# A change to a kernel

A Trainium2 kernel in raw Bass. Each change is traced through the code before it is run; then its result is given, and at the end why.

## The inputs

From the reference program:

~~~python
D_MODEL = 1024
BATCH = 1
SEQ = 256
DEPTH = 2
CTX_LEN = 256
GRID_W = 64
NORM_EPS = 1e-6
ML_HEADS = 4
ML_DK = 256
ML_DV = 256
ML_W = ML_HEADS * ML_DV
ML_CHUNK = 128
DA_HEADS = 8
DA_DH = 64
DA_DV = 2 * DA_DH
DA_QK_W = DA_HEADS * 2 * DA_DH
DA_V_W = DA_HEADS * DA_DV
Q_BLOCK = 128
ROPE_BASE = 10000.0
FN_GROUPS = 4
FN_GC = 256
FN_W = FN_GROUPS * FN_GC
N_BRANCH = 3
D_FF = -(-8 * D_MODEL // (3 * 256)) * 256
IN_SPLITS = (ML_DK * ML_HEADS, ML_DK * ML_HEADS, ML_W, ML_W, 4 * ML_HEADS,
             DA_QK_W, DA_QK_W, DA_V_W, FN_W, N_BRANCH * D_MODEL)
D_IN = sum(IN_SPLITS)
DEPTH_2 = 1
MIX_WIDTH = D_MODEL
HG_WIDTH = MIX_WIDTH // 2
HG_HEADS = 4
HG_DK = HG_WIDTH // HG_HEADS
HG_CHUNK = 64
S5_WIDTH = MIX_WIDTH - HG_WIDTH
S5_GROUP = 16
S5_GROUPS = S5_WIDTH // S5_GROUP
S5_STATE = 64
IN_WIDTH = 4 * HG_WIDTH + S5_WIDTH
PEER_HEADS = 8
PEER_NKEYS = 128
PEER_EXPERTS = PEER_NKEYS * PEER_NKEYS
PEER_TOPK = 16
PEER_QDIM = 256
PEER_HALF = PEER_QDIM // 2
def setup_inputs(seed=0):
    out = dict(first_inputs(seed))
    for name, value in second_inputs(seed + 1).items():
        if name != "x":
            out[name + "_2"] = value
    return out
def setup_inputs(seed=0):
    import zlib
    import numpy as np
    out = dict(_drawn_inputs(seed))
    spreads = {}
    factors = {'norm_g': 4.022,
     'ml_head_g': 8.0,
     'da_lam': 6.959,
     'da_head_g': 8.0,
     'ada_b_2': 5.743,
     'norm_mix_w_2': 8.0,
     'norm_ffn_w_2': 49.148,
     'hg_lower_bounds_2': 8.0,
     'hg_gnorm_w_2': 24.313,
     's5_a_re_2': 64.0,
     's5_a_im_2': 26.696,
     's5_log_dt_2': 31.848,
     's5_b_re_2': 36.52,
     's5_b_im_2': 37.2,
     's5_c_re_2': 38.416,
     's5_c_im_2': 31.856,
     's5_glu_w_2': 6.065,
     's5_glu_b_2': 64.0,
     'final_norm_w_2': 8.389}
    for name, (base, spread) in spreads.items():
        noise = np.random.default_rng([zlib.crc32(name.encode()), seed]).standard_normal(out[name].shape)
        drawn = base * np.exp(spread * noise) if base else spread * noise
        out[name] = __import__('jax').numpy.asarray(drawn.astype(out[name].dtype))
    for name, factor in factors.items():
        out[name] = (out[name] * factor).astype(out[name].dtype)
    return out
~~~

## The kernel

This version passes the check below. Parts that the changes do not touch are left out, as marked.

~~~python
import math
from contextlib import ExitStack, contextmanager
from itertools import chain
import numpy as np
import concourse.bass as bass
from concourse import mybir
F32 = mybir.dt.float32
U32 = mybir.dt.uint32
I32 = mybir.dt.int32
ALU = mybir.AluOpType
ACT = mybir.ActivationFunctionType
AX = mybir.AxisListType
P = 128
D = 1024
KT = D // P
NCTX, NLAT = 256, 256
T = NCTX + NLAT
DEPTH = 2
EPS = 1e-6
CHUNK = 256
SLOTS = 4
BANKS = 8
ML_HEADS, ML_D = 4, 256
DA_HEADS, DA_DH = 8, 64
FN_GROUPS, FN_C = 4, 256
D_FF = -(-8 * D // (3 * 256)) * 256
COL_Q, COL_K, COL_V, COL_O, COL_GATE = 0, 1024, 2048, 3072, 4096
COL_DAQ = COL_GATE + 4 * ML_HEADS
COL_DAK, COL_DAV = COL_DAQ + 1024, COL_DAQ + 2048
COL_FN = COL_DAV + 1024
COL_MERGE = COL_FN + 1024
ML_COLUMNS, DA_COLUMNS, FN_COLUMNS = (COL_K, COL_Q, COL_O, COL_V), (COL_DAQ, COL_DAK, COL_DAV), (COL_FN,)
# ... lines 33 to 36 left out
S5_CHUNKS = NLAT // S5_STEP
PEER_H, PEER_K, PEER_N = 8, 16, 128
PEER_SLOTS = PEER_H * PEER_K
# ... lines 40 to 46 stand in the diff
VEC = {}
def _pack_columns():
    at = 0
    for name, width in (("c", 24), ("b_ada", 2 * 48), ("norm_g", 2 * 2 * KT), ("ml_head_g", 2 * KT), ("da_head_g", 2 * KT),
# ... lines 51 to 66 left out
class Chain:
    def __init__(self, engine, semaphore):
        self.engine, self.semaphore, self.n = engine, semaphore, 0
    def mark(self, instruction):
        instruction.then_inc(self.semaphore, 1)
        self.n += 1
        return self.n
    def wait(self, n=None):
        self.engine.wait_ge(self.semaphore, self.n if n is None else n)
    def __call__(self, instruction):
        self.mark(instruction)
        self.wait()
class Core:
    def __init__(self, nc, ctx):
        self.nc = nc
        def sb(name, shape, dtype=F32):
            return ctx.enter_context(nc.sbuf_tensor(name, shape, dtype))
        self.cst = sb("constants_sb", [P, N_CST])
        self.vec = sb("vectors_sb", [P, N_VEC])
        self.x = sb("stream", [P, KT, T])
        self.h = sb("normed", [P, KT, T])
        self.big = sb("branches", [P, 3 * KT, T])
        self.mg = sb("merged", [P, KT, T])
        self.ring = sb("weight_ring", [P, SLOTS, KT, CHUNK])
# ... lines 91 to 97 stand in the diff
        self.work = sb("work", [P, 15360])
        self.first_product = sb("first_product", [P, 2, NCTX])
        self.psum = ctx.enter_context(nc.psum_tensor("banks", [P, BANKS, 512], F32))
        self.banks = [self.psum[:, i, :] for i in range(BANKS)]
# ... lines 102 to 105 left out
        self.product = sem("product")
        self.drained = sem("drained")
        self.vec_done = sem("vec_done")
        self.act_done = sem("act_done")
        self.pool_done = sem("pool_done")
        self.vec_out = sem("vec_out")
        self.act_out = sem("act_out")
# ... lines 113 to 116 left out
        self.turned = sem("turned")
# ... lines 118 to 120 left out
        self.powers = sem("powers")
        self.ranked = sem("ranked")
        self.copied = sem("copied")
        self.cleared = sem("cleared")
        self.merged = sem("merged")
        self.averaged = sem("averaged")
        self.inverted = sem("inverted")
        self.rooted = sem("rooted")
        self.scaled = sem("scaled")
        self.moved = sem("moved")
        self.carried = sem("carried")
        self.paired = sem("paired")
# ... lines 133 to 155 left out
        self.conditioned = sem("conditioned")
        self.lambdas_loaded = sem("lambdas_loaded")
        self.stream_loaded = [sem(f"stream_loaded{i}") for i in range(2)]
        self.chunk_loaded = [sem(f"chunk_loaded{i}") for i in range(START_TILES * P // CHUNK)]
# ... lines 160 to 247 left out
    def constant(self, name):
        at, width = CST[name]
        return self.cst[:, at:at + width]
    def vector(self, name, lo=0, hi=None):
        at, width = VEC[name]
        return self.vec[:, at + lo:at + (width if hi is None else hi)]
# ... lines 254 to 272 left out
def rows(w):
# ... lines 274 to 277 left out
def fetch(c, engine, loads, wait_free=None):
# ... lines 279 to 286 left out
class Modulation:
    def __init__(self, c, a, parts, rows=(), at=ADA_AT, group=ADA_GROUP, n_rows=3, spare=None):
        self.c, self.a, self.asked = c, a, rows
        self.groups = [(which, t0, min(group, hi - t0), conditions)
                       for which, lo, hi, conditions in parts for t0 in range(lo, hi, group)]
        self.parts = parts
        if rows:
            c.rows_n += 1
        self.turn = c.rows_n
        self.before = c.ada_used_n
# ... lines 297 to 300 left out
        self.rows = c.work[:, at:at + n_rows * D].rearrange("p (a d) -> p a d", d=D)
# ... lines 302 to 309 left out
    def gpsimd(self, pool):
        c = self.c
        if self.asked:
            lo, hi = self.asked
            pool.dma_start(self.rows[:, lo:hi, :], self.a["condition_rows"][lo:hi].partition_broadcast(P)
                           ).then_inc(c.rows_loaded, 16)
        for i, (which, t0, nt, _) in enumerate(self.groups):
            n = self.before + i
            if n >= ADA_SLOTS:
                pool.wait_ge(c.ada_used, n - ADA_SLOTS + 1)
            pool.dma_start(self.slots[n % ADA_SLOTS][:, 0:nt, :], self.a["ada_turned"][which, :, t0:t0 + nt, :]
                           ).then_inc(c.ada_loaded[n % ADA_SLOTS], 16)
    def scalar(self, act):
        c = self.c
        if self.asked:
            lo, hi = self.asked
            act.wait_ge(c.rows_loaded, 16 * self.turn)
            act.activation(self.rows[:, lo:hi, :], self.rows[:, lo:hi, :], ACT.Silu).then_inc(c.rows_ready, 1)
    def vector(self, dve, chain):
        for _ in self.tiles(dve):
            pass
    def tiles(self, dve):
        c = self.c
        dve.wait_ge(c.rows_ready, self.turn)
        n = self.summed
        for i, (which, t0, nt, conditions) in enumerate(self.groups):
# ... lines 336 to 338 left out
            for t in range(nt):
                for condition in conditions:
# ... lines 341 to 344 left out
                    last = dve.tensor_tensor_reduce(out=out, in0=slot[:, t, :], in1=self.rows[:, row, :], scale=1.0,
                                                    scalar=0.0, op0=ALU.mult, op1=ALU.add,
                                                    accum_out=c.mods[which][:, t0 + t, condition:condition + 1])
# ... lines 348 to 350 left out
            dve.sem_inc(c.ada_used, 1)
            if i == len(self.groups) - 1:
                for which, lo, hi, conditions in self.parts:
                    name, base = (("b_ada", 48 * which) if which < 2 else ("ada_b_2", 0))
                    for condition in conditions:
                        out = c.mods[which][:, lo:hi, condition]
                        dve.tensor_tensor(out, out, c.vector(name, base + lo, base + hi), ALU.add).then_inc(c.ada_summed, 1)
# ... lines 358 to 482 stand in the diff
    lo = 0 if full else NCTX
    n = T - lo
    first = lo // NCTX
    tiles = [t for t in range(4) if t * P >= lo]
    streams = range(first, 2)
    H, PAIRS, FG = ML_HEADS, DA_HEADS // 2, FN_GROUPS
    had = list(c.ahead_n)
    def at(lo_, *shape):
        view = c.work[:, lo_:lo_ + math.prod(shape)]
# ... lines 492 to 509 left out
    headg, stats = at(COL_AT + 80, KT), at(COL_AT + 88, 2 * len(tiles), 8)
    assert COL_AT + 88 + 64 < 15360
    eps = at(COL_AT + 152, 1)
    scratch = c.mg[:].rearrange("p k t -> p (k t)")
# ... lines 514 to 519 stand in the diff
    q, k = ([at(HALF * i + which * 2 * T, 2, T) for i in range(2)] for which in range(2))
    v = [at(HALF * i + 4 * T, 4, 2 * P) for i in range(2)]
    rot = at(6 * T, 2, NLAT)
    pr, aw = at(A_AT, 4, T), at(A_AT + 4 * T, 2, T)
    sq, rs = (at(A_AT + (6 + i) * T, T) for i in range(2))
    aT = [c.mg[:, 4 * half:4 * half + 4, :] for half in range(2)]
# ... lines 526 to 550 left out
    def jobs_to_end_of(piece):
        kind, turn, i = pieces[piece]
# ... lines 553 to 557 left out
    def column(piece):
        kind, turn, i = pieces[piece]
# ... lines 560 to 580 left out
    def da_steps():
        for pair in range(PAIRS):
            for number in range(DA_JOBS):
                item = (pair * per_pair + number) if full else (pair * per_pair + number // 2 if number % 2 == 0 else None)
                if pair + 1 < PAIRS:
                    yield item, "da", pair + 1, number
                elif full:
# ... lines 588 to 590 left out
        for extra in range(3):
            yield items + extra, None, 0, 0
    with c.stage() as block:
# ... lines 594 to 599 stand in the diff
            for piece in range(SLOTS, len(pieces)):
                if piece == 6:
                    sp.wait_ge(c.gate_lowered, 1)
                    sp.dma_start(a["rows"][:, 0:2], out_rows[0:H, 0:2]).then_inc(c.gate_stored, 16)
                    sp.wait_ge(c.gate_stored, 16)
                    rows_of(0)
                    rows_of(1)
                if piece in (10, 14):
                    head = piece // 4
                    sp.wait_ge(c.ml_shifted, 8 * (head - 1))
                    rows_of(head)
                sp.wait_ge(c.product, jobs_to_end_of(piece - SLOTS))
                col = column(piece)
                sp.dma_start(c.ring[:, piece % SLOTS], w_in[:, :, col:col + CHUNK]).then_inc(c.loaded[piece % SLOTS], 16)
            fetch(c, sp, following, lambda s: sp.wait_ge(c.product, jobs_to_end_of(len(pieces) - SLOTS + s)))
        @block.tensor
        def _(pe):
# ... lines 617 to 650 left out
            def gate_turn():
                pe.wait_ge(c.gate_lowered, 1)
                pe.wait_ge(c.gate_raised, 1)
                for x, source in enumerate((g, e)):
                    for d in range(2):
                        for j in range(4):
                            col = 32 * x + (4 * d + j) * H
# ... lines 658 to 712 left out
                    last = pe.matmul(proj_bank(tile)[:, half * NLAT:(half + 1) * NLAT], c.constant("turn"),
                                     x[pair % 2][:, half, NCTX:T], start=True, stop=True)
# ... lines 715 to 728 left out
            def turn(i):
                if not 0 <= i < items:
                    return
                pe.wait_ge(c.da_mixed, i + 1)
                pe.wait_ge(c.da_spread, i)
                summed = len([x for x in range(i) if ends_half(x - 2)])
                if summed:
                    pe.wait_ge(c.da_averaged, summed)
                for j in range(keys(i) // P):
                    last = pe.transpose(c.banks[4][:, j * P:(j + 1) * P], aw[:, i % 2, j * P:(j + 1) * P], c.constant("ident"))
                last.then_inc(c.da_turned, 1)
# ... lines 740 to 833 left out
        @block.scalar
        def _(act):
            def gate_inputs():
                act.wait_ge(c.gate_product, 1)
                for j in range(4):
                    act.activation(gates[0:H, j, :], c.banks[0][32 * j:32 * j + H, :], ACT.Identity,
                                   bias=c.vector("gate_b", layer, layer + 1)[32 * j:32 * j + H]).then_inc(c.gate_in, 1)
            def gate_logs():
                act.wait_ge(c.gate_folded, 1)
# ... lines 843 to 848 stand in the diff
            def open_gate(head, half):
                tile = head * ML_JOBS + 4 + half
                act.wait_ge(c.product, tile + 1)
                if head >= 2:
                    act.wait_ge(c.ml_placed, (head - 1) * len(tiles))
                act.activation(ml_o[head % 2][:, half, lo:T], proj_bank(tile)[:, lo:T], ACT.Sigmoid).then_inc(c.opened, 1)
            def raise_(head, j):
                for d in range(2):
                    a0, a1 = reach(d, j)
                    act.wait_ge(c.ml_shifted, 8 * head + 2 * j + d + 1)
                    act.activation(A[d][:, j, a0:a1], A[d][:, j, a0:a1], ACT.Exp).then_inc(c.ml_raised, 1)
# ... lines 860 to 865 left out
            def ml_level(head, x):
# ... lines 867 to 870 left out
                act.activation(hs[done % 2], hs[done % 2], ACT.Copy, scale=stat[:, done % 2, 6:7]).then_inc(c.ml_leveled, 1)
            def powers(i):
# ... lines 873 to 875 left out
                for x in range(2):
                    u = (2 * i + x) % 4
                    act.activation(pr[:, u, 0:keys(i)], c.banks[u][:, 0:keys(i)], ACT.Exp, bias=stats[:, i % per_pair, x:x + 1],
                                   scale=DA_DH ** -0.5, accum_out=stats[:, i % per_pair, 2 + x:3 + x]).then_inc(c.da_exp, 1)
            def spread(i):
                pair, half, t = place_of(i)
                act.wait_ge(c.da_turned, i + 1)
                act.activation(aT[half][:, 0:keys(i) // P, t * P:(t + 1) * P],
                               c.banks[4][:, 0:keys(i)].rearrange("p (j t) -> p j t", t=P), ACT.Copy).then_inc(c.da_spread, 1)
            def square(i):
                act.wait_ge(c.da_out, i // per_half + 1)
                act.activation(sq[:, lo:T], c.banks[5][:, 0:n], ACT.Square).then_inc(c.da_squared, 1)
            def root(i):
# ... lines 889 to 891 left out
                act.activation(rs[:, lo:T], c.banks[4][:, 0:n], ACT.Ln, scale=1.0 / P, bias=eps).then_inc(c.da_averaged, 1)
                act.wait_ge(c.da_averaged, i // per_half + 1)
                act.activation(rs[:, lo:T], rs[:, lo:T], ACT.Exp, scale=-0.5).then_inc(c.da_rooted, 1)
            def fn_spread(group):
                for x, s in enumerate(streams):
                    act.wait_ge(c.fn_turned, len(streams) * group + x + 1)
# ... lines 898 to 900 left out
                    turned = c.banks[2 * (group % 2) + s].rearrange("p (h n) -> p h n", h=2)
                    act.activation(by_part[group % 2][:, :, 0, s, :], turned[:, :, 0:EVEN], ACT.Copy).then_inc(c.fn_spread, 1)
                    act.activation(by_part[group % 2][:, :, 1, s, 1:ODD + 1], turned[:, :, EVEN:FN_C], ACT.Copy).then_inc(c.fn_spread, 1)
            def fn_lift(group):
                act.wait_ge(c.fn_even, group + 1)
# ... lines 906 to 911 stand in the diff
            open_gate(0, 0)
            open_gate(0, 1)
            for head in range(H):
                for step in range(ML_JOBS):
                    if step < 4:
                        raise_(head, step)
                    if head + 1 < H and step in (5, 6):
                        open_gate(head + 1, step - 5)
                    x = step - OUT_STEP - 1
                    if 0 <= x < len(tiles):
# ... lines 922 to 941 left out
        @block.vector
        def _(dve):
            chain = Chain(dve, c.vec_done)
            def gate_apart():
                dve.memset(wg_apart, 0.0).then_inc(c.gate_cleared, 1)
                dve.wait_ge(c.gate_cleared, 1)
# ... lines 948 to 953 stand in the diff
                for d in range(2):
                    f = gates[0:H, 2 * d + 1, :]
                    chain(dve.tensor_scalar(e[0:H, d], f, -1.0, None, ALU.mult))
                    chain(dve.tensor_tensor(e[0:H, d], e[0:H, d], f, ALU.min))
                dve.sem_inc(c.gate_folded, 1)
            def gate_sums():
                dve.wait_ge(c.gate_logged, 2)
                for d in range(2):
                    chain(dve.scalar_tensor_tensor(logf[0:H, d], gates[0:H, 2 * d + 1, :], 0.0, e[0:H, d], ALU.min, ALU.subtract))
                ones = c.constant("ones")[0:H, 0:1]
# ... lines 964 to 970 left out
            def gate_maxima():
# ... lines 972 to 978 left out
                dve.sem_inc(c.gate_lowered, 1)
            def gate_columns():
# ... lines 981 to 983 left out
                dve.sem_inc(c.gate_copied, 1)
            def ml_copy(head, number):
# ... lines 986 to 991 left out
                elif number < 4:
                    dve.tensor_copy(ml_q[buf][:, number - 2, lo:T], proj_bank(tile)[:, lo:T]).then_inc(c.copied, 1)
                else:
                    dve.tensor_copy(ml_v[buf][:, number - 6, 0:ML_D], proj_bank(tile)[:, 0:ML_D]).then_inc(c.copied, 1)
            def shift(head, j):
                if j == 0:
                    dve.wait_ge(c.ml_rows[head % 2], 16 * (head // 2 + 1))
                    if head:
                        dve.wait_ge(c.ml_out, head * len(tiles))
# ... lines 1001 to 1004 left out
            def mix(head, j):
# ... lines 1006 to 1010 left out
                chain.wait()
# ... lines 1012 to 1017 left out
            def join(head, x):
                done, t = head * len(tiles) + x, tiles[x]
                its, out = stat[:, done % 2], hs[done % 2]
                both = [c.banks[2 + 2 * (done % 2) + d] for d in range(2)]
# ... lines 1022 to 1063 left out
            def rope(pair, which, x):
# ... lines 1065 to 1068 left out
                dve.tensor_tensor(rot[:, 1], proj_bank(tile)[:, NLAT:2 * NLAT], c.constant("sin"), ALU.mult).then_inc(c.copied, 1)
# ... lines 1070 to 1072 left out
                chain.wait()
                for half in range(2):
                    chain.mark(dve.tensor_tensor(x[:, half, NCTX:T], x[:, half, NCTX:T], rot[:, half], ALU.add))
                chain.wait()
                if which == TURN_K:
                    dve.sem_inc(c.da_roped, 1)
            def maxima(i):
# ... lines 1080 to 1083 left out
                dve.tensor_scalar(its[:, 0:2], its[:, 6:8], -(DA_DH ** -0.5), None, ALU.mult).then_inc(c.da_max, 1)
            def combine(i):
# ... lines 1086 to 1093 left out
                dve.scalar_tensor_tensor(aw[:, i % 2, 0:w], p0, its[:, 4:5], p1, ALU.mult, ALU.subtract).then_inc(c.da_mixed, 1)
            def scale(i):
# ... lines 1096 to 1105 left out
            def fn_place(group):
# ... lines 1107 to 1111 left out
                inner = slice(1, ODD + 1)
                ahead, back = slice(0, EVEN), slice(NLAT - 1, EVEN - 1, -1)
# ... lines 1114 to 1117 left out
                dve.scalar_tensor_tensor(high[:, :, back], x[:, :, inner], plus, y[:, :, inner], ALU.mult, ALU.subtract
                                         ).then_inc(c.fn_placed, 1)
                dve.wait_ge(c.fn_placed, 4 * (group + 1))
                dve.tensor_copy(high[0:1, :, back], high[0:1, :, inner])
# ... lines 1122 to 1128 stand in the diff
                    gate_sums()
                if number == 4:
                    gate_maxima()
# ... lines 1132 to 1179 left out
class Spread:
    def __init__(self, modulations):
        self.modulations = modulations
    def gpsimd(self, pool):
        for its in self.modulations:
            its.gpsimd(pool)
    def scalar(self, act):
        for its in self.modulations:
            its.scalar(act)
    def tiles(self, dve):
        for its in self.modulations:
            yield from its.tiles(dve)
def tail_of_all(c, a, w_in, besides, following):
    parts = [(0, NCTX, 0), (NCTX, T, 1)]
    wide = len(parts)
    mod, mod_next = c.mods[0], c.mods[1]
    weight_sums = c.work[:, 0:4096].rearrange("p (b s k m) -> p b s k m", b=2, s=4, k=KT // 2)
    token_sums = c.work[:, SUMS_AT:SUMS_AT + 4096].rearrange("p (s k t) -> p s k t", s=4, k=KT // 2)
    GATE_AT = SUMS_AT + 4096
    gates = [c.work[:, GATE_AT + i * 2 * T:GATE_AT + (i + 1) * 2 * T] for i in range(2)]
    mean, rstd = (c.work[:, GATE_AT + i * T:GATE_AT + (i + 1) * T] for i in range(2))
# ... lines 1201 to 1209 left out
    WAVE = 6
# ... lines 1211 to 1217 left out
    for kind, i, chunk in merges:
# ... lines 1219 to 1227 left out
    W_UP = W_OUT + NC
# ... lines 1229 to 1246 left out
        kind, i, _ = folded[n]
# ... lines 1248 to 1251 left out
        kind, i, chunk = folded[n]
# ... lines 1253 to 1263 left out
    with c.stage() as block:
        @block.sync
        def _(sp):
            down = [(s, chunk, cut) for s, (chunk, _, _) in enumerate(down_steps) for cut in range(len(cuts))]
            def chunk_of(weight, col0, chunk, k0=0, nk=KT):
                return weight[:, k0:k0 + nk, col0 + chunk * CHUNK:col0 + (chunk + 1) * CHUNK]
            def wait_used(n):
                if n < NC:
                    sp.wait_ge(c.product, 2 * (n + 1))
                elif n < W_OUT:
                    sp.wait_ge(c.folded_product, 4 * (n - NC + 1))
                elif n < W_UP:
                    sp.wait_ge(c.product, P_OUT + 2 * (step_of(out_steps, n - W_OUT, wide - 1) + 1))
                elif n < W_UP + WAVE // 2:
                    sp.wait_ge(c.product, P_UP + 2 * (n - W_UP + 1))
                elif n < W_DOWN:
                    sp.wait_ge(c.folded_product, 4 * (n - weight_of(len(merges)) + len(merges) + 1))
                else:
                    s, _, cut = down[n - W_DOWN]
                    if cut == len(cuts) - 1:
                        sp.wait_ge(c.product, P_DOWN + 2 * (s + 1))
                    else:
                        sp.wait_ge(c.slot_used, s * (len(cuts) - 1) + cut + 1)
            sources = [chunk_of(w_in, COL_MERGE + i * D, chunk) if kind == "gate" else chunk_of(branch_w[i], 0, chunk)
                       for kind, i, chunk in merges]
            sources += [chunk_of(w_out, 0, chunk) for chunk in range(NC)] + [chunk_of(w_up, 0, chunk) for chunk in range(NF)]
            sources += [chunk_of(w_down, 0, chunk, *cuts[cut]) for _, chunk, cut in down]
            for n, source in enumerate(sources, NC):
                if n >= SLOTS:
                    wait_used(n - SLOTS)
                sp.dma_start(c.ring[:, n % SLOTS, 0:source.shape[1], :], source).then_inc(c.loaded[n % SLOTS], 16)
            n_all = NC + len(sources)
            fetch(c, sp, following, lambda s: wait_used(max(n for n in range(n_all) if n % SLOTS == s)))
        @block.tensor
        def _(pe):
# ... lines 1299 to 1363 left out
            held = {}
# ... lines 1365 to 1380 left out
            held = [weights(W_UP + chunk) for chunk in range(WAVE // 2)]
# ... lines 1382 to 1416 left out
        def _(dve):
            chain = Chain(dve, c.vec_done)
            conditioning = besides.tiles(dve)
            def condition(n_tiles):
# ... lines 1421 to 1496 left out
            def scale(p, done):
# ... lines 1498 to 1607 left out
        def _(pool):
            besides.gpsimd(pool)
def latent_tail(c, a, w_in, besides, following):
    layer = 1
    mod, mod_next = c.mods[1], c.mods[2]
    lat = slice(NCTX, T)
    gate, = c.carve((KT, T))
    mean, rstd, both = (c.work[:, i * T:(i + 1) * T] for i in range(3))
# ... lines 1616 to 1622 left out
    WAVE = 6
# ... lines 1624 to 1634 left out
    def chunk_of(weight, col0, chunk, k0=0, nk=KT):
        return weight[:, k0:k0 + nk, col0 + chunk * CHUNK:col0 + (chunk + 1) * CHUNK]
    with c.stage() as block:
# ... lines 1638 to 1677 left out
        def _(pe):
# ... lines 1679 to 1742 left out
            held = [weights() for _ in range(WAVE // 2)]
# ... lines 1744 to 1776 left out
        def _(dve):
# ... lines 1778 to 1783 left out
            def scale(done, by):
# ... lines 1785 to 1810 left out
            for j in range(NF):
                dve.wait_ge(c.cleared, 3 * KT + j + 1)
                dve.wait_ge(c.product, P_UP + NF + j + 1)
                out = ffn[:, j, lat]
                dve.tensor_tensor(out, bank(B_UP + NF + j)[:, 0:NLAT], out, ALU.mult).then_inc(c.drained, 1)
# ... lines 1816 to 1826 left out
            dve.tensor_tensor(both[:, lat], both[:, lat], mean[:, lat], ALU.mult).then_inc(c.inverted, 1)
            scale(2, both)
        @block.scalar
        def _(act):
            def shift(first, of, tile, which):
                for k in range(KT):
                    act.wait_ge(c.scaled, first + k + 1)
                    out = c.h[:, k, lat]
                    act.activation(out, out, ACT.Identity, bias=of[:, tile + k, which:which + 1]).then_inc(c.moved, 1)
            for i in range(3):
                besides[i].scalar(act)
                for t in range(KT):
                    if i == 1:
                        act.wait_ge(c.drained, t + 1)
                    elif i == 2:
                        act.wait_ge(c.merged, t + 1)
                    act.wait_ge(c.product, 2 * KT * i + t + 1)
                    act.activation(gate[:, t, lat], bank(t)[:, 0:NLAT], ACT.Sigmoid).then_inc(c.cleared, 1)
            for t in range(KT):
                act.wait_ge(c.drained, D_OUT + t + 1)
                act.activation(c.h[:, t, lat], c.x[:, t, lat], ACT.Square).then_inc(c.squared, 1)
            act.wait_ge(c.inverted, 1)
            act.activation(rstd[:, lat], mean[:, lat], ACT.Sqrt).then_inc(c.rooted, 1)
            shift(0, mod, 3 * KT, 1)
            besides[3].scalar(act)
            for j in range(NF):
                act.wait_ge(c.product, P_UP + j + 1)
                act.activation(ffn[:, j, lat], bank(B_UP + j)[:, 0:NLAT], ACT.Silu).then_inc(c.cleared, 1)
            for t in range(KT):
                act.wait_ge(c.drained, D_DOWN + t + 1)
                its = c.x[:, t, lat]
                act.activation(c.h[:, t, lat], its, ACT.Square).then_inc(c.squared, 1)
                act.activation(c.mg[:, t, lat], its, ACT.Square, scale=c.vector("final_g", t, t + 1)).then_inc(c.squared, 1)
            act.wait_ge(c.inverted, 2)
            act.activation(both[:, lat], both[:, lat], ACT.Sqrt).then_inc(c.rooted, 1)
            act.activation(mean[:, lat], mean[:, lat], ACT.Sqrt).then_inc(c.rooted, 1)
            shift(KT, mod_next, 0, 0)
        @block.gpsimd
        def _(pool):
            for i in range(4):
                if i == 3:
                    pool.wait_ge(c.merged, 2 * KT)
                besides[i].gpsimd(pool)
# ... lines 1870 to 1877 stand in the diff
    besides = [TablePart(s5.outputs, s5.load), TablePart(s5.rows),
               TablePart(lambda dve, chain: (s5.tables(dve, chain), s5.inputs(dve, chain))),
               Modulation(c, a, [(2, 0, 48, one)], rows=(2, 3), at=3 * T)]
    for layer in range(DEPTH):
        c.mod = c.mods[layer]
# ... lines 1883 to 1889 stand in the diff
                 head_loads(rows(a["w_in_2"][0]), (4 * HG_W, 4 * HG_W + CHUNK, HG_W, HG_W + CHUNK), 0))
        if full:
            tail_of_all(c, a, w_in, between, after)
        else:
            latent_tail(c, a, w_in, besides, after)
class S5Weights:
# ... lines 1896 to 1905 left out
        self.wide = [c.work[:, at + i * 512:at + (i + 1) * 512] for i in range(18)]
        self.scratch = [c.work[:, at + i * 1024:at + (i + 1) * 1024] for i in range(2)]
# ... lines 1908 to 1922 left out
        for part in parts:
# ... lines 1924 to 2008 left out
    def rows(self, dve, chain):
# ... lines 2010 to 2040 left out
        for _ in range(2):
# ... lines 2042 to 2063 left out
    def scalar(self, act):
        pass
    def gpsimd(self, pool):
        if self.load:
            self.load(pool)
def mixer(c, a, s5, following):
    w_in, glu, w_out = rows(a["w_in_2"][0]), rows(a["s5_glu_w_2"][0]), rows(a["w_out_2"][0])
# ... lines 2071 to 2075 left out
    def flat(at, n):
# ... lines 2077 to 2098 left out
    mean, rstd = flat(0, NLAT), flat(NLAT, NLAT)
# ... lines 2100 to 2105 left out
        part = slice(32 * strip, 32 * strip + 32)
# ... lines 2107 to 2116 left out
        def _(sp):
            sp.dma_start(bt, a["s5_bt"].rearrange("r p i n -> p r i n")).then_inc(c.side_loaded, 16)
            loads = ([w_in[:, :, col + s * CHUNK:col + (s + 1) * CHUNK] for col in (0, 2 * HG_W, 3 * HG_W) for s in range(2)]
                     + [glu[:, :, s * CHUNK:(s + 1) * CHUNK] for s in range(2)]
                     + [w_out[:, :, s * CHUNK:(s + 1) * CHUNK] for s in range(D // CHUNK)])
            for i, source in enumerate(loads, SLOTS):
                sp.wait_ge(c.product, FREED[i - SLOTS])
                sp.dma_start(c.ring[:, i % SLOTS, 0:source.shape[1], :], source).then_inc(c.loaded[i % SLOTS], 16)
            fetch(c, sp, following, lambda s: sp.wait_ge(c.out_product, 2 * s + 2))
        @block.gpsimd
        def _(pool):
            pool.wait_ge(c.scored, HALF - R + 1)
            pool.memset(at, 0.0).then_inc(c.at_cleared, 1)
            pool.wait_ge(c.powers, 4)
            for tile in range(4):
                pool.wait_ge(c.merged, tile + 1)
                pool.tensor_tensor(out_s5[:, tile], y[:, tile], gate[:, tile], ALU.mult).then_inc(c.gated, 1)
# ... lines 2134 to 2371 left out
                chain.mark(dve.scalar_tensor_tensor(its, c.constant("ident"), c.vector("s5_d", quarter, quarter + 1), its,
                                                    ALU.mult, ALU.add))
# ... lines 2374 to 2503 left out
def peer(c, a, out_rows):
    H, K, S = PEER_H, PEER_K, PEER_SLOTS
# ... lines 2506 to 2536 left out
    class Search:
        def __init__(self, dve, unit):
            self.dve, self.unit, self.n = dve, unit, IN_SEARCH * unit + IN_HALVES
        def mark(self, instruction):
            instruction.then_inc(c.searched, 1)
            self.n += 1
            return self.n
        def wait(self, n=None):
            self.dve.wait_ge(c.searched, self.n if n is None else n)
# ... lines 2546 to 2624 left out
    with c.stage() as block:
        units = [(u, u // H) for u in range(2 * H)]
        @block.gpsimd
        def _(pool):
            for e in range(2 * H * K):
                if e % K == 0:
                    pool.wait_ge(c.ranked, e // K + 1)
                if e >= R:
                    pool.wait_ge(c.product, e - R + 1)
                elif e >= R // 2:
                    pool.wait_ge(c.queried, e - R // 2 + 1)
                pool.indirect_dma_start(
                    out=fetched[e % R], out_offset=None, in_=a["experts"],
                    in_offset=bass.IndirectOffsetOnAxis(ap=experts_u[:, e:e + 1], axis=0)
                ).then_inc(c.gathered[e % R], 16)
        @block.vector
        def _(dve):
            def body(u, t):
                parts = [iter(())] * 2
# ... lines 2644 to 2662 left out
            def ending(t):
# ... lines 2664 to 2679 left out
                def scaled():
# ... lines 2681 to 2835 left out
        def _(sp):
            sp.dma_start(keys, a["keys"]).then_inc(c.side_loaded, 16)
            for i, head in enumerate(PEER_LATE):
                sp.dma_start(late_slots[i], wq[:, :, head * CHUNK:(head + 1) * CHUNK]).then_inc(c.late_loaded[i], 16)
            for t in range(2):
                sp.wait_ge(c.copied, 6 * t + 6)
                sp.dma_start(out_rows[t * P:(t + 1) * P, :], tokens[:, t, :]).then_inc(c.stored, 16)
            sp.wait_ge(c.stored, 32)
def second_block(c, a, s5, out):
    c.mod = c.mods[2]
# ... lines 2846 to 2885 left out
def pack_constants():
# ... lines 2887 to 2895 left out
    turn = np.zeros((P, P))
# ... lines 2897 to 2903 left out
    r, col = np.repeat(np.arange(NLAT // 64, dtype=np.float32), 64), np.tile(np.arange(64, dtype=np.float32), NLAT // 64)
# ... lines 2905 to 2925 left out
def pack_inputs(x):
# ... lines 2927 to 2935 left out
    wide = np.stack([x["w_ada"][0], x["w_ada"][1], x["ada_w_2"][0]])
# ... lines 2937 to 2942 left out
    for part, (bn, cn) in enumerate((("s5_b_re_2", "s5_c_re_2"), ("s5_b_im_2", "s5_c_im_2"))):
# ... lines 2944 to 2956 left out
def kernel(**inputs):
# ... lines 2958 to 2962 left out
    a["rows"] = nc.dram_tensor("rows", (ML_HEADS, 4, T), F32, kind="Internal").ap()
# ... lines 2964 to 2968 left out
~~~

## The check

Each version is built for the chip and then run in the instruction-level simulator with its race detector on. The run must end, and the outputs must be finite and agree with the reference within bounds. A version can fail by a data race, a semaphore race, a deadlock, NaN or inf, wrong values, a read of memory that it has not written, or a refusal by the build. The simulator fills memory that was never written with NaN and refuses most reads of bytes that still belong to an earlier tile.

## Change 1, to the kernel above

~~~diff
--- before.py
+++ after.py
@@ -40,7 +40,7 @@
 PEER_RING = 8
 PEER_EARLY, PEER_LATE, PEER_ROWS_UNIT = (0, 1, 2, 3), (4, 5, 6, 7), 5
 ADA_FIRST = 2 * KT
-START_TILES = 10
+START_TILES = ADA_FIRST
 ADA_SLOTS, ADA_GROUP = 2, 3
 ADA_AT = KT * T
 SUMS_AT, SPARE_AT, ADA_BESIDE_AT = 4096, 10240, 11264
@@ -91,7 +91,6 @@
         self.mods = [sb(f"modulation{i}", [P, 48, 2]) for i in range(3)]
         self.mod = self.mods[0]
         self.modA = sb("norm_scales", [P, 2, KT])
-        self.cond = sb("condition", [P, 3, KT])
         self.lam = sb("lambda", [P, 16])
         self.s5_kept = sb("s5_kept", [P, 3, S5_TILES])
         self.hg_bounds = sb("hg_bounds", [P, 6, 4])
@@ -358,125 +357,130 @@
                         n += 1
                 dve.wait_ge(c.ada_summed, n)
             yield
-def start(c, a, parts, following):
+def start(c, a, following):
     conditions, streams = (0, 1), ((0, NCTX), (NCTX, T))
-    PE_TILES = START_TILES
-    chunks = PE_TILES * P // CHUNK
+    chunks = START_TILES * P // CHUNK
+    tiles = CHUNK // P
     flat = c.big[:].rearrange("p k t -> p (k t)")
-    held = [flat[:, i * KT * CHUNK:(i + 1) * KT * CHUNK].rearrange("p (k n) -> p k n", k=KT) for i in range(chunks)]
-    scratch, lambdas = c.work[:, 0:DA_DH], c.work[:, DA_DH:DA_DH + 2 * 4 * DA_DH]
+    held = [flat[:, i * KT * CHUNK:(i + 1) * KT * CHUNK].rearrange("p (k n) -> p k n", k=KT) for i in range(6)]
+    held += [c.mg[:, 4 * i:4 * i + 4, :].rearrange("p k t -> p (k t)").rearrange("p (k n) -> p k n", k=KT) for i in range(2)]
+    wide = c.work[:, 0:KT * 32].rearrange("p (k m) -> p k m", k=KT)
+    pick = c.work[:, 512:514]
     mean, rstd = c.work[:, 1024:1024 + T], c.work[:, 1536:1536 + T]
-    rows_out = c.work[:, 2048:2048 + PE_TILES * P]
+    partial = c.work[:, 2048:2048 + chunks * CHUNK].rearrange("p (i n) -> p i n", i=chunks)
     early = CST["upper"][0]
-    MEAN, LAMBDAS, MOD = 1, 2, 3
-    BY_ACT = 6
+    PICK, MEAN, SCALES = 1, 2, 3
+    BY_ACT = 7
+    first_tile = [((chunks // 2 + i) % chunks) * tiles for i in range(chunks)]
     with c.stage() as block:
         @block.sync
         def _(sp):
             sp.dma_start(c.vec[:], a["vectors"]).then_inc(c.side_loaded, 16)
             sp.dma_start(c.cst[:, 0:early], a["constants"][:, 0:early]).then_inc(c.side_loaded, 16)
-            sp.dma_start(held[0], a["w_ada_first"][0]).then_inc(c.chunk_loaded[0], 16)
             for half in range(2):
                 part = slice(half * KT // 2, (half + 1) * KT // 2)
                 sp.dma_start(c.x[:, part], a["residual"][:, part]).then_inc(c.stream_loaded[half], 16)
-            sp.dma_start(lambdas, a["lambdas"]).then_inc(c.lambdas_loaded, 16)
-            for i in range(1, chunks):
-                sp.dma_start(held[i], a["w_ada_first"][i]).then_inc(c.chunk_loaded[i], 16)
+            for i in range(chunks):
+                sp.dma_start(held[i], a["w_ada_first"][first_tile[i] // tiles]).then_inc(c.chunk_loaded[i], 16)
             fetch(c, sp, following[0:1])
             sp.dma_start(c.cst[:, early:], a["constants"][:, early:]).then_inc(c.constants_loaded, 16)
             for s in range(1, SLOTS):
                 sp.dma_start(c.ring[:, s], following[s]).then_inc(c.ahead[s], 16)
                 c.ahead_n[s] += 1
-        @block.gpsimd
-        def _(pool):
-            for part in parts:
-                part.gpsimd(pool)
         @block.tensor
         def _(pe):
-            pe.wait_ge(c.conditioned, 1)
-            def chunk(i):
-                pe.wait_ge(c.chunk_loaded[i], 16)
-                for k in range(KT):
-                    last = pe.matmul(c.banks[i][0:2, 0:CHUNK], c.cond[:, 0:2, k], held[i][:, k, :], start=k == 0, stop=k == KT - 1)
-                last.then_inc(c.product, 1)
-            chunk(0)
             pe.wait_ge(c.side_loaded, 32)
             for k in range(KT):
                 pe.wait_ge(c.squared, k + 1)
                 last = pe.matmul(c.banks[7][:], c.constant("ones"), c.h[:, k, :], start=k == 0, stop=k == KT - 1)
             last.then_inc(c.pe_out, 1)
-            for i in range(1, chunks):
+            def chunk(i):
+                pe.wait_ge(c.chunk_loaded[i], 16)
+                if i >= 4:
+                    pe.wait_ge(c.drained, i - 3)
+                for step in range(2):
+                    for group in range(4):
+                        last = pe.matmul(c.banks[i % 4][32 * group:32 * group + 32, 0:CHUNK], wide[:, 2 * group + step, :],
+                                         held[i][:, 2 * group + step, :], start=step == 0, stop=step == 1)
+                last.then_inc(c.product, 1)
+            def turn(i):
+                pe.wait_ge(c.drained, i + 1)
+                for j in range(tiles):
+                    tile = first_tile[i] + j
+                    last = pe.matmul(c.banks[6][:, tile * 2:(tile + 1) * 2], partial[:, i, j * P:(j + 1) * P], pick,
+                                     start=True, stop=True)
+                last.then_inc(c.turned, 1)
+            pe.wait_ge(c.conditioned, 1)
+            pe.wait_ge(c.vec_out, PICK)
+            for i in range(chunks):
                 chunk(i)
-            for tile in range(PE_TILES):
-                if tile % 2 == 0:
-                    pe.wait_ge(c.drained, tile // 2 + 1)
-                last = pe.transpose(c.banks[6][:, tile * 2:(tile + 1) * 2], rows_out[0:2, tile * P:(tile + 1) * P],
-                                    c.constant("ident")[0:2, 0:2])
-            last.then_inc(c.turned, 1)
+                if i in (chunks // 2, chunks - 1):
+                    turn(i - 1)
+                elif i:
+                    turn(i - 1)
+            turn(chunks - 1)
         @block.scalar
         def _(act):
             act.wait_ge(c.side_loaded, 32)
-            act.activation(c.cond[:], c.vector("c").rearrange("p (a k) -> p a k", a=3), ACT.Silu).then_inc(c.conditioned, 1)
-            parts[0].scalar(act)
+            act.wait_ge(c.cleared, 1)
+            act.activation(wide[:, :, 0:2].rearrange("p k a -> p a k"), c.vector("c", 0, 2 * KT).rearrange("p (a k) -> p a k", a=2),
+                           ACT.Silu).then_inc(c.conditioned, 1)
             for k in range(KT):
                 act.wait_ge(c.stream_loaded[k // (KT // 2)], 16)
                 act.activation(c.h[:, k, :], c.x[:, k, :], ACT.Square).then_inc(c.squared, 1)
+            def copy(i):
+                act.wait_ge(c.product, i + 1)
+                act.activation(partial[:, i, :], c.banks[i % 4][:, 0:CHUNK], ACT.Copy).then_inc(c.drained, 1)
+            for i in range(chunks // 2):
+                copy(i)
             act.wait_ge(c.vec_out, MEAN)
             act.activation(rstd, mean, ACT.Sqrt).then_inc(c.rooted, 1)
-            for i in range(chunks):
-                act.wait_ge(c.product, i + 1)
-                act.activation(rows_out[0:2, i * CHUNK:(i + 1) * CHUNK], c.banks[i][0:2, 0:CHUNK], ACT.Copy).then_inc(c.drained, 1)
-            act.wait_ge(c.vec_out, LAMBDAS)
-            act.activation(c.lam[:, 8:12], c.lam[:, 0:4], ACT.Exp).then_inc(c.act_out, 1)
-            act.wait_ge(c.vec_out, MOD)
-            for k in range(BY_ACT):
-                part = c.h[:, k, slice(*streams[0])]
-                act.activation(part, part, ACT.Identity, bias=c.mod[:, k, 0:1], scale=c.modA[:, 0, k:k + 1])
+            for i in range(chunks // 2, chunks):
+                copy(i)
+            for n in range(BY_ACT):
+                k, condition = n // 2, n % 2
+                act.wait_ge(c.merged, condition + 1)
+                act.wait_ge(c.scaled, n + 1)
+                part = c.h[:, k, slice(*streams[condition])]
+                act.activation(part, part, ACT.Identity, bias=c.mod[:, k, condition:condition + 1])
         @block.vector
         def _(dve):
             chain = Chain(dve, c.vec_done)
+            dve.memset(wide, 0.0).then_inc(c.cleared, 1)
             dve.wait_ge(c.side_loaded, 32)
-            parts[0].vector(dve, chain)
+            groups = c.constant("ident").rearrange("p (g m) -> p m g", m=32)
+            chain(dve.tensor_reduce(pick, groups[:, 0:2, :], AX.X, ALU.add))
+            dve.sem_inc(c.vec_out, 1)
             dve.wait_ge(c.pe_out, 1)
             chain(dve.tensor_scalar(mean, c.banks[7][:], 1.0 / D, EPS, ALU.mult, ALU.add))
             chain(dve.reciprocal(mean, mean))
             dve.sem_inc(c.vec_out, 1)
-            dve.wait_ge(c.lambdas_loaded, 16)
-            lq = lambdas.rearrange("p (l a d) -> p l a d", l=DEPTH, a=4)
-            for layer in range(DEPTH):
-                for pair in range(2):
-                    col = 2 * layer + pair
-                    chain(dve.tensor_tensor(scratch, lq[:, layer, 2 * pair, :], lq[:, layer, 2 * pair + 1, :], ALU.mult))
-                    chain(dve.reduce_sum(c.lam[:, col:col + 1], scratch, AX.X))
-            dve.sem_inc(c.vec_out, 1)
-            parts[1].vector(dve, chain)
-            dve.wait_ge(c.rooted, 1)
-            for k in range(KT):
-                chain.mark(dve.tensor_tensor(c.h[:, k, :], c.x[:, k, :], rstd, ALU.mult))
-            chain.wait()
-            dve.wait_ge(c.act_out, 1)
-            for layer in range(DEPTH):
-                init = 0.8 - 0.6 * math.exp(-0.3 * layer)
-                e = c.lam[:, 8 + 2 * layer:10 + 2 * layer]
-                chain(dve.tensor_tensor(c.lam[:, 12 + layer:13 + layer], e[:, 0:1], e[:, 1:2], ALU.subtract))
-                chain(dve.tensor_scalar(c.lam[:, 14 + layer:15 + layer], c.lam[:, 12 + layer:13 + layer], init, None, ALU.add))
-            dve.wait_ge(c.turned, 1)
-            turned = c.banks[6][:, 0:2 * PE_TILES].rearrange("p (t a) -> p t a", a=2)
+            turned = c.banks[6][:, 0:2 * START_TILES].rearrange("p (t a) -> p t a", a=2)
+            dve.wait_ge(c.turned, chunks // 2)
             for condition in conditions:
-                chain.mark(dve.tensor_tensor(c.mod[:, 0:PE_TILES, condition], turned[:, :, condition], c.vector("b_ada", 0, PE_TILES),
-                                             ALU.add))
+                chain.mark(dve.tensor_tensor(c.mod[:, KT:2 * KT, condition], turned[:, KT:2 * KT, condition],
+                                             c.vector("b_ada", KT, 2 * KT), ALU.add))
             chain.wait()
             for condition in conditions:
                 chain.mark(dve.scalar_tensor_tensor(c.modA[:, condition, :], c.mod[:, KT:2 * KT, condition], 1.0,
                                                     c.vector("norm_g", 0, KT), ALU.add, ALU.mult))
             chain.wait()
-            dve.sem_inc(c.vec_out, 1)
+            dve.wait_ge(c.rooted, 1)
             for k in range(KT):
                 for condition in conditions:
-                    if condition == 0 and k < BY_ACT:
-                        continue
-                    part = c.h[:, k, slice(*streams[condition])]
-                    dve.tensor_scalar(part, part, c.modA[:, condition, k:k + 1], c.mod[:, k, condition:condition + 1], ALU.mult, ALU.add)
+                    part = slice(*streams[condition])
+                    dve.scalar_tensor_tensor(c.h[:, k, part], c.x[:, k, part], c.modA[:, condition, k:k + 1], rstd[:, part],
+                                             ALU.mult, ALU.mult).then_inc(c.scaled, 1)
+            dve.wait_ge(c.turned, chunks)
+            for condition in conditions:
+                dve.tensor_tensor(c.mod[:, 0:KT, condition], turned[:, 0:KT, condition], c.vector("b_ada", 0, KT), ALU.add
+                                  ).then_inc(c.merged, 1)
+            dve.wait_ge(c.merged, 2)
+            dve.wait_ge(c.scaled, 2 * KT)
+            for n in range(BY_ACT, 2 * KT):
+                k, condition = n // 2, n % 2
+                part = c.h[:, k, slice(*streams[condition])]
+                dve.tensor_scalar(part, part, c.mod[:, k, condition:condition + 1], None, ALU.add)
 def head_loads(w_in, columns, turn):
     return [w_in[:, :, bass.ds(turn * CHUNK + col, CHUNK)] for col in columns]
 def branches(c, a, layer, w_in, full, following):
@@ -514,6 +518,8 @@
     wg = scratch[:, 0:KT * 16].rearrange("p (k x) -> p k x", k=KT)
     wg_apart = scratch[:, KT * 16:KT * 16 + KT * P].rearrange("p (k x) -> p k x", k=KT)
     gates = scratch[:, KT * 16 + KT * P:KT * 16 + KT * P + 4 * T].rearrange("p (a t) -> p a t", a=4)
+    LAM_AT = KT * 16 + KT * P + 4 * T
+    lambdas, lambda_products = scratch[:, LAM_AT:LAM_AT + 8 * DA_DH], scratch[:, LAM_AT + 8 * DA_DH:LAM_AT + 12 * DA_DH]
     b, g, m = (at(A_AT + i * 2 * T, 2, T) for i in range(3))
     out_rows = at(HALF, 4, T)
     logf, e = out_rows[:, 0:2], out_rows[:, 2:4]
@@ -594,6 +600,8 @@
         @block.sync
         def _(sp):
             sp.dma_start(wg, w_in[:, :, COL_GATE:COL_GATE + 16]).then_inc(c.gate_loaded, 16)
+            if full:
+                sp.dma_start(lambdas, a["lambdas"]).then_inc(c.lambdas_loaded, 16)
             def rows_of(head):
                 sp.dma_start(bc[head % 2], a["rows"][head, 0:2].rearrange("a t -> (a t)").partition_broadcast(P)
                              ).then_inc(c.ml_rows[head % 2], 16)
@@ -843,6 +851,9 @@
                 act.activation(e[0:H], e[0:H], ACT.Exp).then_inc(c.gate_logged, 1)
                 act.wait_ge(c.gate_logged, 1)
                 act.activation(e[0:H], e[0:H], ACT.Ln, bias=1.0).then_inc(c.gate_logged, 1)
+            def lambda_powers():
+                act.wait_ge(c.paired, 4)
+                act.activation(c.lam[:, 8:12], c.lam[:, 0:4], ACT.Exp).then_inc(c.powers, 1)
             def gate_floor():
                 act.wait_ge(c.gate_lowered, 1)
                 act.activation(e[0:H], m[0:H], ACT.Exp, scale=-1.0).then_inc(c.gate_raised, 1)
@@ -906,6 +917,8 @@
                 if group >= 2:
                     act.wait_ge(c.fn_placed, 4 * (group - 1))
                 act.activation(lifted[group % 2][:, used], c.banks[6 - 2 * (group % 2)][:, used], ACT.Copy).then_inc(c.fn_lifted, 1)
+            if full:
+                lambda_powers()
             gate_inputs()
             gate_logs()
             gate_floor()
@@ -948,6 +961,22 @@
                 dve.wait_ge(c.gate_loaded, 16)
                 apart = wg_apart.rearrange("p k (j x) -> p k j x", j=4)[:, :, :, 0:H]
                 dve.tensor_copy(apart, wg.rearrange("p k (j x) -> p k j x", j=4)).then_inc(c.gate_apart, 1)
+            def lambda_sums():
+                dve.wait_ge(c.lambdas_loaded, 16)
+                lq = lambdas.rearrange("p (l a d) -> p l a d", l=DEPTH, a=4)
+                products = lambda_products.rearrange("p (i d) -> p i d", i=4)
+                for i in range(4):
+                    chain.mark(dve.tensor_tensor(products[:, i], lq[:, i // 2, 2 * (i % 2), :], lq[:, i // 2, 2 * (i % 2) + 1, :], ALU.mult))
+                chain.wait()
+                for i in range(4):
+                    dve.reduce_sum(c.lam[:, i:i + 1], products[:, i], AX.X).then_inc(c.paired, 1)
+            def lambda_differences():
+                dve.wait_ge(c.powers, 1)
+                for i in range(DEPTH):
+                    init = 0.8 - 0.6 * math.exp(-0.3 * i)
+                    e_ = c.lam[:, 8 + 2 * i:10 + 2 * i]
+                    chain(dve.tensor_tensor(c.lam[:, 12 + i:13 + i], e_[:, 0:1], e_[:, 1:2], ALU.subtract))
+                    chain(dve.tensor_scalar(c.lam[:, 14 + i:15 + i], c.lam[:, 12 + i:13 + i], init, None, ALU.add))
             def gate_fold():
                 dve.wait_ge(c.constants_loaded, 16)
                 dve.wait_ge(c.gate_in, 4)
@@ -1122,7 +1151,11 @@
             gate_apart()
             chain(dve.memset(eps, EPS))
             chain(dve.tensor_scalar(headg, c.vector("da_head_g", layer * KT, (layer + 1) * KT), keep, None, ALU.mult))
+            if full:
+                lambda_sums()
             for number in range(ML_JOBS):
+                if number == 1 and full:
+                    lambda_differences()
                 if number == 2:
                     gate_fold()
                 if number == 3:
@@ -1870,8 +1903,6 @@
 def first_block(c, a, s5):
     both, one = (0, 1), (0,)
     c.mod = c.mods[0]
-    at_start = [Modulation(c, a, [(0, START_TILES, START_TILES + ADA_GROUP, both)], rows=(0, 2)),
-                Modulation(c, a, [(0, START_TILES + ADA_GROUP, ADA_FIRST, both)])]
     room = dict(at=ADA_BESIDE_AT, group=1, n_rows=2, spare=c.work[:, SPARE_AT:SPARE_AT + D])
     between = Spread([Modulation(c, a, [(0, ADA_FIRST, 32, both)], rows=(0, 2), **room), Modulation(c, a, [(0, 32, 48, both)], **room),
                       Modulation(c, a, [(1, 0, ADA_FIRST, both)], **room), Modulation(c, a, [(1, ADA_FIRST, 48, (1,))], **room)])
@@ -1883,7 +1914,7 @@
         full = layer < DEPTH - 1
         w_in = rows(a["w_in"][layer])
         if layer == 0:
-            start(c, a, at_start, head_loads(w_in, ML_COLUMNS, 0))
+            start(c, a, head_loads(w_in, ML_COLUMNS, 0))
         merge_first = first_loads(rows(a["w_br_ml"][0]), 0, D // CHUNK) if full else first_loads(w_in, COL_MERGE, D // CHUNK)
         branches(c, a, layer, w_in, full, merge_first)
         after = (head_loads(rows(a["w_in"][layer + 1]), ML_COLUMNS, 0) if full else
~~~

### Trace

1. The hunks in order.
- `START_TILES` goes from 10 to 16, so `chunk_loaded` has 16*128/256 = 8 semaphores.
- `self.cond` goes.
- `start` is rewritten. It uses `held[0..7]` in `c.big` and `c.mg`, then `wide`, `pick`, `mean`, `rstd` and `partial` in `c.work`. It uses banks 0-3, 6 and 7, and the semaphores `cleared`, `conditioned`, `squared`, `product`, `drained`, `turned`, `pe_out`, `vec_out`, `rooted`, `scaled`, `merged`.
- `branches` gains `lambdas` and `lambda_products` in `c.mg`, a DMA on `lambdas_loaded`, `lambda_powers` (ACT), and `lambda_sums` and `lambda_differences` (DVE) on `paired` and `powers`.
- `first_block` drops `at_start` and its argument.

2. Space. `c.big` holds 24*512 = 12288 floats and six slots of 8*256 = 2048 fill it exactly. Each of the last two is `c.mg[:, 4*i:4*i+4, :]`, again 2048 floats. In `c.work`, `wide` is 0:256, `pick` 512:514, `mean` 1024:1536, `rstd` 1536:2048 and `partial` 2048:4096. Nothing overlaps.

3. Chunk order. `first_tile[i] = ((4+i)%8)*2` gives 8, 10, 12, 14, 0, 2, 4, 6. The load reads `w_ada_first[first_tile[i] // tiles]`, indices 4..7 then 0..3. The packing of `w_ada_first` is left out. `turn(i)` writes columns `tile*2` of bank 6 with the same `first_tile`, so the tile numbers agree.

4. Are all operands of the chunk matmuls written? DVE runs `dve.memset(wide, 0.0)` with `cleared`. ACT waits for it and writes Silu into columns 0:2 with `conditioned`. PE waits for `conditioned`, so the zero columns are ordered too. The source `c.vector("c", 0, 2 * KT)` has 16 values as a=2, k=8, and the output view is [p, 2, 8]. Shapes match.

5. Accumulation. For group 0..3 the output is `banks[i % 4][32g:32g+32, 0:256]`, with `start` on step 0. PE order is four starts then four stops, so four groups are open in one bank. The Trainium skill's PSUM page makes the zero region bank × written quadrants, and groups in different quadrants are independent. Each group owns one quadrant, so no start clears another. Positions 0/32/64/96 are legal output column tiles. All 128 partitions are written before `copy(i)` reads them.

6. Does the sum come out right? Row 32g+m holds condition m summed over k-tiles 2g and 2g+1. `groups` is `ident` as [p, m, g], and reducing over g for m in 0:2 gives 1 where p%32 == m. `partial.T @ pick` then adds the four groups for each condition. Output is [128, 2]. `early` ends at "upper"; the old code already used `ident` here after `side_loaded` 32, so the read is covered by that load.

7. Bank reuse. `chunk(4)` waits `drained` 1, the copy of bank 0 by `copy(0)`. `chunk(7)` waits 4 for bank 3. `turn(0)` waits `drained` 1, `turn(7)` waits 8. ACT makes copies 0..3, then waits `vec_out` 2, then copies 4..7. DVE reaches 2 after `pe_out`, which PE gives before any chunk. PE also needs `vec_out` 1, given after the `pick` reduce that needs only `side_loaded`. No cycle closes.

8. The branch `if i in (chunks // 2, chunks - 1)` and its `elif i` both call `turn(i - 1)`. PE runs chunk 0, chunk 1, turn 0, ..., chunk 7, turn 6, turn 7. Each turn runs once, for eight `turned` counts.

9. Is the first read of bank 6 safe? DVE waits `turned` 4 and reads `turned[:, KT:2*KT]`, columns 16:32, the tiles of turns 0..3. PE goes on with chunk 5, then turn 4, which writes columns 0:4 of the same bank. Turn 4 waits only `drained` 5, an ACT count. No line orders DVE's read before turn 4, so nothing rules out a bank collision on hardware. The bytes are disjoint, and `start=True` clears bits, not data, so the values read are stable.

10. How near are those accesses? After turn 3, PE must first finish chunk 5: eight fp32 matmuls of 256 columns, after a 1 MiB load of `held[5]`. DVE has by then normally been waiting at `turned` 4, and its two reads of 8 elements are short. An overlap needs DVE delayed past a whole chunk. A detector that tests only byte overlap, or overlap in time, sees none; one that demands ordering per bank would object. This point stays open.

11. Modulation. `modA` is built after a `chain.wait()`. DVE then writes `c.h` from `c.x`, `modA` and `rstd` after `rooted`. PE's reads of the squares ended at `pe_out`, waited for earlier. `scaled` counts n = 2k+condition in loop order, and ACT waits `scaled` n+1 and `merged` condition+1 for n 0..6. DVE waits `merged` 2 and `scaled` 16, then takes n 7..15. The regions are disjoint: n=6 is k 3, condition 0 and n=7 is k 3, condition 1. The result is x*rstd*modA + mod, as before.

12. The second read of bank 6 waits `turned` 8, after every PE write to it. `mod[:, 0:KT]` and `mod[:, KT:2*KT]` are different columns.

13. Removed `Modulation` parts. They covered tiles 10..15, now produced by PE. `rows_n` rises at construction, and the next object has its own `rows=(0, 2)` load, so counts drop consistently. Users of `c.cond` outside the printed lines cannot be checked.

14. Lambdas. `LAM_AT` = 128 + 1024 + 2048 = 3200, and the end is 3200 + 768 = 3968, below 4096. `wg`, `wg_apart` and `gates` stop at 3200. DVE waits `lambdas_loaded` 16, marks four products, waits, then does four sums with `paired`. ACT waits `paired` 4, raises them and gives `powers`. DVE waits `powers` 1 at job 1. ACT does this first, DVE's sums precede its loop, so there is no cycle. Later writes to `c.mg` by `aT` come from ACT, which already waited `paired` 4. Other uses of `paired` or `powers` in this stage, if any, are in lines left out.

15. The lambda arithmetic keeps columns 0..3, 8..11, 12+i and 14+i. For layer 1 `full` is false, but `c.lam` is persistent and both layers were filled in layer 0.

16. Weighing. Values, counts and spaces close. The riskiest new access is DVE's read of bank 6 columns 16:32 beside PE's later turns. `dve.wait_ge(c.turned, chunks // 2)` closes it for data but not for bank ordering, and chunk 5 stands between in time. A pass is the likelier forecast, with a bank conflict as the main alternative.

Verdict before the run: it passes the check (chance of passing: 64 in 100).

### Result

The version failed with a data race.

~~~text
PsumBankConflict: PSUM bank conflict (core 0): PE WRITE(banks) and the earlier DVE READ(banks) both use PSUM bank 6, partitions 0-31, and nothing orders them: the earlier instruction is DVE instruction #6 and engine PE is only synchronized with DVE instructions through #4.
Prior Instruction I-265 : DVE TensorTensor out=[dt.float32@modulation0_set+17:[[96, 128], [2, 8]]] in=[dt.float32@banks_set+3089:[[4096, 128], [2, 8]], dt.float32@vectors_sb_set+32:[[331, 128], [1, 8]]] op=AluOpType.add  update:S[vec_done]++1
Current Instruction I-159 :  PE Matmult wait:S[drained]>=5 out=[dt.float32@banks_set+3072:[[4096, 128], [1, 2]]] in=[dt.float32@work_set+512:[[15360, 128], [1, 2]], dt.float32@work_set+3072:[[15360, 128], [1, 128]]] start_tensor_calc=True stop_tensor_calc=True tile_size=(128, 128) tile_position=(0, 0) 
~~~

## Trying a fix

Step 9 found it. DVE #6 is the condition 1 add (`banks_set+3089` = 3072+17); PE's matmul is `turn(4)`, tile 0, waiting `drained` 5. PE knows DVE only through #4, the reciprocal. Before `turn(4)`, PE needs a count given after both adds; unused `SCALES` names it.

~~~diff
--- before.py
+++ after.py
@@ -415,7 +415,7 @@
             for i in range(chunks):
                 chunk(i)
-                if i in (chunks // 2, chunks - 1):
-                    turn(i - 1)
-                elif i:
+                if i == chunks // 2 + 1:
+                    pe.wait_ge(c.vec_out, SCALES)
+                if i:
                     turn(i - 1)
             turn(chunks - 1)
@@ -462,4 +462,5 @@
                                              c.vector("b_ada", KT, 2 * KT), ALU.add))
             chain.wait()
+            dve.sem_inc(c.vec_out, 1)
             for condition in conditions:
                 chain.mark(dve.scalar_tensor_tensor(c.modA[:, condition, :], c.mod[:, KT:2 * KT, condition], 1.0,
~~~

The third `vec_out` increment follows the completion of both adds, and PE waits for it before `turn(4)`; later turns follow in PE order. The adds need only `turned` 4, given by `turn(3)`, so no cycle arises. `vec_out` ends at 3, as before the change, and the waits for 1 and 2 count earlier DVE increments. The second read already waits for all eight turns. What remains is a hidden fault in the lambda code or in left-out uses of `paired` and `powers`. Chance of passing: 84 in 100.

The patched version passed the check.

The run confirms that the wait on `vec_out` 3 before `turn(4)` orders both half-way adds before PE's next write to bank 6, and that no second fault fails the check; the patched version was not run on a chip. This cures the fault. It gives up the freedom of `turn(4)`, and of the PE work queued behind it, to run before those adds. Merging the two branch arms changes nothing.

## Why change 1 failed

The rule that decides the case is in the Trainium skill's PSUM page: guard PSUM by bank × quadrant, not by address. Before the change, one `last.then_inc(c.turned, 1)` after all the transposes kept DVE out of bank 6 until PE had written it for the last time.

A chip is exposed too: the same page reports an error status and mostly wrong read data when such accesses overlap. Chunk 5 stands between, so an overlap needs a late DVE; not run.

The trace in hindsight. Step 9 had the fault: "No line orders DVE's read before turn 4". Step 10 then discounted it because "An overlap needs DVE delayed past a whole chunk", and step 16 turned that into a likely pass. It was left open whether the detector compares bytes or overlap in time. The check is stated to run with a race detector, and the message objects because "nothing orders them"; distance in time gives no order. Step 9 was also wrong to conclude from disjoint bytes that "the values read are stable": the Trainium skill's PSUM page says that colliding readers mostly get wrong data even at disjoint columns of the bank, so step 16's statement that the wait closes the read "for data" falls with it.

Step 9 rightly calls `drained` 5 "an ACT count". Followed through ACT's wait on `vec_out`, that count orders PE after DVE's reciprocal and no further, just short of the two adds. The patched version carries that order past the adds with one more count of the same semaphore.

Comparing the starting kernel's single count after all the transposes with the new half-way wait would have shown what was lost.

To carry over. When one wait after all writes to a PSUM bank is split so that a reader starts half-way, check that the writer's later writes to that bank, in the quadrants that the reader touches, wait for the reader, or use another bank; disjoint columns and time between them give no order.
